# A change to a kernel

A Trainium2 kernel in raw Bass. Each change is traced through the code before it is run; then its result is given, and at the end why.

## The inputs

From the reference program:

~~~python
D_MODEL = 1024
BATCH = 1
SEQ = 1024
DEPTH = 1
D_MIX = D_MODEL
D_HGRN = D_MIX // 2
D_CONV = D_MIX - D_HGRN
HGRN_HEAD_DIM = 128
HGRN_HEADS = D_HGRN // HGRN_HEAD_DIM
CHUNK = 64
CONV_WIDTH = 31
CONV_PAD = CONV_WIDTH // 2
N_IN = 5 * D_HGRN + 2 * D_CONV
PEER_HEADS = 8
PEER_KEYS = 128
PEER_EXPERTS = PEER_KEYS * PEER_KEYS
PEER_TOPK = 16
PEER_DKEY = 256
PEER_HALF = PEER_DKEY // 2
PEER_BLOCK = 128
EPS = 1e-6
kernel_name = 'hgrn2_conformer_peer_hybrid_encoder'
_drawn_inputs = setup_inputs
def setup_inputs(seed: int = 0) -> dict:
    key = jax.random.key(seed)
    ks = jax.random.split(key, 24)
    nrm = jax.random.normal
    f32 = jnp.float32
    Dm = D_MODEL
    return {
        'x': nrm(ks[0], (BATCH, SEQ, Dm), f32),
        'c': nrm(ks[1], (BATCH, Dm), f32),
        'ada_w': nrm(ks[2], (DEPTH, Dm, 6 * Dm), f32) * (0.5 * Dm ** -0.5),
        'ada_b': nrm(ks[3], (DEPTH, 6 * Dm), f32) * 0.02,
        'norm_mix_g': 1.0 + 0.05 * nrm(ks[4], (DEPTH, Dm), f32),
        'w_in': nrm(ks[5], (DEPTH, Dm, N_IN), f32) * Dm ** -0.5,
        'lb_gamma_fwd': 0.1 * nrm(ks[6], (DEPTH + 1, D_HGRN), f32),
        'lb_gamma_bwd': 0.1 * nrm(ks[7], (DEPTH + 1, D_HGRN), f32),
        'hgrn_norm_g': 1.0 + 0.05 * nrm(ks[8], (DEPTH, D_HGRN), f32),
        'conv_w': nrm(ks[9], (DEPTH, CONV_WIDTH, D_CONV), f32) * CONV_WIDTH ** -0.5,
        'conv_b': 0.02 * nrm(ks[10], (DEPTH, D_CONV), f32),
        'conv_ln_g': 1.0 + 0.05 * nrm(ks[11], (DEPTH, D_CONV), f32),
        'conv_ln_b': 0.02 * nrm(ks[12], (DEPTH, D_CONV), f32),
        'w_out': nrm(ks[13], (DEPTH, D_MIX, Dm), f32) * D_MIX ** -0.5,
        'norm_ffn_g': 1.0 + 0.05 * nrm(ks[14], (DEPTH, Dm), f32),
        'peer_wq': nrm(ks[15], (DEPTH, Dm, PEER_HEADS * PEER_DKEY), f32) * Dm ** -0.5,
        'peer_keys1': nrm(ks[16], (DEPTH, PEER_KEYS, PEER_HALF), f32) * PEER_HALF ** -0.5,
        'peer_keys2': nrm(ks[17], (DEPTH, PEER_KEYS, PEER_HALF), f32) * PEER_HALF ** -0.5,
        'peer_u': nrm(ks[18], (DEPTH, PEER_EXPERTS, Dm), f32) * Dm ** -0.5,
        'peer_v': nrm(ks[19], (DEPTH, PEER_EXPERTS, Dm), f32),
        'final_ada_w': nrm(ks[20], (Dm, 2 * Dm), f32) * (0.5 * Dm ** -0.5),
        'final_ada_b': 0.02 * nrm(ks[21], (2 * Dm,), f32),
        'final_norm_g': 1.0 + 0.05 * nrm(ks[22], (Dm,), f32),
    }
def setup_inputs(seed=0):
    import zlib
    import numpy as np
    out = dict(_drawn_inputs(seed))
    spreads = {}
    factors = {'norm_mix_g': 2.798,
     'lb_gamma_fwd': 8.0,
     'lb_gamma_bwd': 8.0,
     'hgrn_norm_g': 3.813,
     'conv_b': 16.163,
     'conv_ln_g': 11.946,
     'conv_ln_b': 29.683,
     'norm_ffn_g': 3.073}
    for name, (base, spread) in spreads.items():
        noise = np.random.default_rng([zlib.crc32(name.encode()), seed]).standard_normal(out[name].shape)
        drawn = base * np.exp(spread * noise) if base else spread * noise
        out[name] = __import__('jax').numpy.asarray(drawn.astype(out[name].dtype))
    for name, factor in factors.items():
        out[name] = (out[name] * factor).astype(out[name].dtype)
    return out
~~~

## The kernel

This version passes the check below. Parts that the changes do not touch are left out, as marked.

~~~python
from contextlib import ExitStack
import numpy as np
import concourse.bass as bass
from concourse import mybir
F32 = mybir.dt.float32
BF16 = mybir.dt.bfloat16
F32R = mybir.dt.float32r
U32 = mybir.dt.uint32
I32 = mybir.dt.int32
ALU = mybir.AluOpType
ACT = mybir.ActivationFunctionType
AX = mybir.AxisListType
P = 128
T = 1024
D = 1024
DC = D // P
HALF = 512
# ... lines 18 to 45 left out
KB = 1024
BASE = 16512
R0 = BASE
F0 = BASE + 128 * KB
C0 = F0 + 72 * KB
# ... lines 51 to 86 left out
def step1(nc, m, io, sem):
    at = m.at
    x = at("s1_x", [P, DC, T], F32, F0)
    ada = at("s1_ada", [P, 2, DC, D], F32, R0 + 64 * KB)
    rows = at("s1_rows", [P, 2, D], F32, F0 + 62 * KB)
    sq = at("s1_sq", [P, 2, T], F32, F0 + 32 * KB)
    r = at("s1_r", [P, T], F32, F0 + 48 * KB)
    raw = at("s1_raw", [P, 2, T], F32, F0 + 40 * KB)
    lbt = at("s1_lbt", [P, 8, HEADS], F32, F0 + 61 * KB)
    col = m.col
    ctx = ExitStack()
    with ctx:
# ... lines 99 to 110 left out
        def _(sp):
            for k in range(DC):
                sp.dma_start(x[:, k, :], io["xT"][k]).then_inc(x_in[k], 16)
            for n in range(4):
                v, ks = n // 2, slice(n % 2 * 4, n % 2 * 4 + 4)
                sp.dma_start(ada[:, v, ks, :], io["ada"][v][:, ks, :]).then_inc(ada_in[n], 16)
# ... lines 117 to 120 left out
        def _(act):
# ... lines 122 to 138 left out
            for k in range(DC):
                act.wait_ge(y_ready, k + 1)
                act.activation(m.hn_hi[:, :, k, :], two(x[:, k, :]), ACT.Copy).then_inc(hi_ready, 1)
# ... lines 142 to 148 left out
        def _(pe):
# ... lines 150 to 158 left out
            for v in range(2):
                pe.wait_ge(ada_in[2 * v], 16)
                pe.wait_ge(ada_in[2 * v + 1], 16)
                for k in range(DC):
                    for h in range(2):
                        c = slice(h * HALF, (h + 1) * HALF)
# ... lines 165 to 174 left out
        def _(dve):
# ... lines 176 to 184 left out
            dve.tensor_scalar(r[:, :], ps_ss[:, :], 1.0 / D, EPS, ALU.mult, ALU.add)
# ... lines 186 to 188 left out
            for d in range(2):
                dve.tensor_tensor(lbt[:, d, :], lbt[:, 4 + 2 * d, :], lbt[:, 5 + 2 * d, :], ALU.add)
# ... lines 191 to 196 left out
            dve.tensor_scalar(m.omlb[:, :, :], m.lb[:, :, :], -1.0, 1.0, ALU.mult, ALU.add)
# ... lines 198 to 201 left out
            dve.tensor_tensor(m.mods[:, 0:2, :], ps_mod[:, :].rearrange("p (v k) -> p v k", v=2),
                              col("mod_b")[:, 0:2 * DC].rearrange("p (v k) -> p v k", v=2), ALU.add)
            dve.drain()
            dve.scalar_tensor_tensor(m.mods[:, 1, :], m.mods[:, 1, :], 1.0, col("g_mix"), ALU.add, ALU.mult)
            dve.drain()
            def remainder(k):
                dve.wait_ge(hi_ready, k + 1)
                dve.tensor_tensor(m.hn_lo[:, :, k, :], two(x[:, k, :]), m.hn_hi[:, :, k, :].bitcast(F32), ALU.subtract)
            for k in range(DC):
                dve.tensor_scalar(x[:, k, :], x[:, k, :], m.mods[:, 1, k:k + 1],
                                  m.mods[:, 0, k:k + 1], ALU.mult, ALU.add).then_inc(y_ready, 1)
# ... lines 213 to 242 left out
def project(pe, out, w_hi, w_lo, x_hi, x_lo, ks=range(DC), halves=range(2), first=0, last=DC - 1):
    for k in ks:
        for h in halves:
            c = slice(h * HALF, (h + 1) * HALF)
            pe.matmul(out[:, c], w_hi[:, k, :], x_hi[:, h, k, :], start=(k == first), stop=False)
            pe.matmul(out[:, c], w_hi[:, k, :], x_lo[:, h, k, :], start=False, stop=False)
        for h in halves:
            c = slice(h * HALF, (h + 1) * HALF)
            mm = pe.matmul(out[:, c], w_lo[:, k, :], x_hi[:, h, k, :], start=False, stop=(k == last))
    return mm
def head_inputs(m):
    h, W = Mem(), 4 * KB
    h.low = [m.at(f"head_low{d}", [P, T], F32, F0 + W * d) for d in range(2)]
    h.kk = [m.at(f"head_k{d}", [P, T], F32, F0 + W * (2 + d)) for d in range(2)]
    h.q, h.vT = (m.at(f"head_{n}", [P, T], F32, F0 + W * k) for n, k in (("q", 4), ("vT", 5)))
    return h
def step2(nc, m, io, sem):
    at, col = m.at, m.col
    A_SLOTS, A_PER = 5, 12
    head0 = m.head
    f = F0 + 28 * KB
# ... lines 264 to 268 left out
    e = R0 + 80 * KB
# ... lines 270 to 273 left out
    with ctx:
# ... lines 275 to 359 left out
        def _(pe):
            def ada_rows(items):
                for n in items:
# ... lines 363 to 366 left out
                    for h in range(2):
                        c = slice(h * HALF, (h + 1) * HALF)
# ... lines 369 to 374 left out
            for c in range(CONV_C):
                w.ready(pe, c, 0)
                pe.wait_ge(sig_ready, c + 1)
                project(pe, ps[0], w.hi[0], w.lo[0], m.hn_hi, m.hn_lo).then_inc(w.used, 1)
                w.ready(pe, c, 1)
                pe.wait_ge(glu_done, c + 1)
                project(pe, ps[1], w.hi[1], w.lo[1], m.hn_hi, m.hn_lo).then_inc(w.used, 1)
                ada_rows(range(c * A_PER, (c + 1) * A_PER))
            for n in range(4):
# ... lines 384 to 390 left out
                project(pe, ps[n % 2], w.hi[n % 2], w.lo[n % 2], m.hn_hi, m.hn_lo).then_inc(w.used, 1)
# ... lines 392 to 411 left out
        def _(dve):
# ... lines 413 to 417 left out
            for c in range(CONV_C):
# ... lines 419 to 422 left out
                dve.tensor_scalar(work[:, :], hp[:, 0:T], cw[:, c, 0:1], bias[:, c:c + 1], ALU.mult, ALU.add)
                for k in range(1, CONV_W):
                    dve.drain()
                    dst = work[:, :] if k < CONV_W - 1 else acc[:, c, :]
                    dve.scalar_tensor_tensor(dst, hp[:, k:k + T], cw[:, c, k:k + 1], work[:, :], ALU.mult, ALU.add)
                dve.drain().then_inc(conv_done, 1)
            dve.wait_ge(mod_ready, 1)
            dve.tensor_tensor(m.mods[:, 2:8, :], ps_var[:, 0:6 * DC].rearrange("p (v k) -> p v k", v=6),
                              col("mod_b")[:, 2 * DC:].rearrange("p (v k) -> p v k", v=6), ALU.add)
            dve.drain()
            for v, g in ((4, "g_ffn"), (7, "g_fin")):
                dve.scalar_tensor_tensor(m.mods[:, v, :], m.mods[:, v, :], 1.0, col(g), ALU.add, ALU.mult)
            dve.drain()
            dve.wait_ge(mu_ready, 1)
            for c in range(CONV_C):
                dve.scalar_tensor_tensor(acc[:, c, :], ps_mu[:, :], -1.0 / DCONV, acc[:, c, :], ALU.mult, ALU.add)
                dve.drain().then_inc(d_ready, 1)
            dve.wait_ge(var_ready, 1)
            dve.tensor_scalar(r[:, :], ps_var[:, :], 1.0 / DCONV, EPS, ALU.mult, ALU.add)
# ... lines 442 to 446 left out
def step3(nc, m, io, sem):
    at = m.at
    W = 4 * KB
    f = [F0 + n * W for n in range(18)]
# ... lines 451 to 457 left out
    e = R0 + 80 * KB
# ... lines 459 to 466 left out
    with ctx:
# ... lines 468 to 491 left out
        def allowed(quad, d):
            t0 = quad // 2 * CHUNK + (quad % 2 * 32 if d == 0 else 0)
            t1 = quad // 2 * CHUNK + (CHUNK if d == 0 else quad % 2 * 32 + 32)
            return slice(32 * quad, 32 * quad + 32), t0, t1
        def place(part, d, odd, i):
            first = odd if d == 0 else 1 - odd
            n = 4 * part + 2 * i + first
# ... lines 499 to 524 left out
        def _(pool):
# ... lines 526 to 535 left out
            for i, k in enumerate(FROM_DRAM):
                if i % 2 == 0:
                    pool.wait_ge(mix_hi, i + 1)
                    pool.tensor_tensor(m.hn_lo[:, :, k, :], two(raw[i][:, :]), m.hn_hi[:, :, k, :].bitcast(F32),
                                       ALU.subtract).then_inc(lo_pool, 1)
        @block.tensor
        def _(pe):
            def project_part(kind, h, ks):
                n = tile_of(kind, h)
                if 0 in ks:
# ... lines 546 to 548 left out
                mm = project(pe, ps[n % 2], w.hi[n % 2], w.lo[n % 2], m.hn_hi, m.hn_lo, ks)
                if DC - 1 in ks:
# ... lines 551 to 554 left out
            def recurrence(h):
# ... lines 556 to 590 left out
                for part in range(4):
                    for odd in range(2):
                        def products(out, j):
                            d = j // 2
                            n, c = place(part, d, odd, j % 2)
                            rows = slice(odd * CHUNK, (odd + 1) * CHUNK)
                            return pe.matmul(out, kt[d][rows, c // 2, :], vtok[rows, c // 2, :], start=True, stop=True)
                        batch(odd, products)
                    project_part("g", h, range(2 * part, 2 * part + 2))
                for b in range(2):
                    pe.wait_ge(pm_used[b], 9 * h + 8)
                for b in range(NB):
                    c = slice(b * P, (b + 1) * P)
                    pe.matmul(po[:, c], vtok[:, b, :], st[0][:, b, :], start=True, stop=False)
                    pe.matmul(po[:, c], vtok[:, b, :], st[1][:, b, :], start=False, stop=False)
                    for n in (2 * b, 2 * b + 1):
                        t = slice(n * CHUNK, (n + 1) * CHUNK)
# ... lines 608 to 627 left out
            def mix_part(k):
                for n in range(2):
                    mm = project(pe, ps[n], w.hi[n], w.lo[n], m.hn_hi, m.hn_lo, (k,), first=FROM_DRAM[0], last=HEADS - 1)
# ... lines 631 to 647 left out
        def _(act):
# ... lines 649 to 722 left out
            for h in range(HEADS):
# ... lines 724 to 747 left out
                if not nxt:
                    act.wait_ge(w.used, NT + 2)
                    for i, k in enumerate(FROM_DRAM):
                        act.wait_ge(mix_in[i], 16)
                        act.activation(m.hn_hi[:, :, k, :], two(raw[i][:, :]), ACT.Copy).then_inc(mix_hi, 1)
# ... lines 753 to 761 left out
            act.activation(m.hn_hi[:, :, HEADS - 1, :], two(o[:, :]), ACT.Copy).then_inc(mix_hi, 1)
            act.wait_ge(stored, 16 * (HEADS - 1))
        @block.vector
        def _(dve):
            chunks = lambda ap: ap.rearrange("p (n c) -> p n c", c=CHUNK)
            def prepare(h):
                for d in range(2):
# ... lines 769 to 776 left out
                    dve.tensor_tensor_scan(rev(qe[d][:, :], d), reset[:, :], rev(low[d][:, :], d), 0.0,
                                           ALU.mult, ALU.add)
# ... lines 779 to 800 left out
            for h in range(HEADS):
# ... lines 802 to 821 left out
                for part in range(4):
                    for odd in range(2):
                        dve.wait_ge(pm_ready[odd], 9 * h + 5 + part)
                    for j in range(4):
                        for d in range(2):
                            n = 4 * part + j
                            c = NCH - 1 - n if d else n
                            if n < NCH - 1:
                                slot = 2 * d + j // 2
                                dve.scalar_tensor_tensor(state[d][:, n + 1, :], state[d][:, n, :], dec[:, d, c:c + 1],
                                                         pm[c % 2][:, slot * P:(slot + 1) * P], ALU.mult, ALU.add)
# ... lines 833 to 835 left out
                if h + 1 == HEADS:
                    for i, k in enumerate(FROM_DRAM):
                        if i % 2:
                            dve.wait_ge(mix_hi, i + 1)
                            dve.tensor_tensor(m.hn_lo[:, :, k, :], two(raw[i][:, :]), m.hn_hi[:, :, k, :].bitcast(F32),
# ... lines 841 to 846 left out
                if h + 1 < HEADS:
                    prepare(h + 1)
                    for b in range(2):
                        dve.wait_ge(pm_ready[b], 9 * h + 9)
                        dve.tensor_scalar(r[:, b * HALF:(b + 1) * HALF], pm[b][:, :], 1.0 / P, EPS, ALU.mult, ALU.add)
# ... lines 852 to 854 left out
            dve.tensor_tensor(m.hn_lo[:, :, HEADS - 1, :], two(o[:, :]), m.hn_hi[:, :, HEADS - 1, :].bitcast(F32),
                              ALU.subtract).then_inc(lo_dve, 1)
def step4(nc, m, io, sem):
    at = m.at
    h1 = at("s4_h1", [P, DC, T], F32, F0)
    x = m.next_x
    sq = at("s4_sq", [P, 2, T], F32, F0 + 56 * KB)
    y = at("s4_y", [P, DC, T], F32, R0 + 80 * KB)
    r = at("s4_r", [P, T], F32, F0 + 64 * KB)
    ctx = ExitStack()
    with ctx:
# ... lines 866 to 886 left out
        def _(act):
# ... lines 888 to 898 left out
            for k in range(DC):
                act.wait_ge(xn_ready, k + 1)
                act.activation(m.hn_hi[:, :, k, :], two(y[:, k, :]), ACT.Identity, bias=m.mods[:, 3, k:k + 1])\
# ... lines 902 to 907 left out
        def _(pe):
# ... lines 909 to 919 left out
            for k in range(2, DC):
                w.ready(pe, k // 2, k % 2)
                pe.wait_ge(h1_ready, k - 1)
                project(pe, ps[k % 2], w.hi[k % 2], w.lo[k % 2], m.hn_hi, m.hn_lo).then_inc(w.used, 1)
# ... lines 924 to 929 left out
        def _(dve):
            for k in range(DC):
                dve.wait_ge(w.used, k + 3)
                dve.wait_ge(x_in[k % 2], 16 * (k // 2 + 1))
                dve.scalar_tensor_tensor(h1[:, k, :], ps[k % 2][:, :], m.mods[:, 2, k:k + 1], x[:, k % 2, :],
                                         ALU.mult, ALU.add).then_inc(h1_ready, 1)
# ... lines 936 to 938 left out
            def remainder(k):
                dve.wait_ge(y_hi, k + 1)
                dve.scalar_tensor_tensor(m.hn_lo[:, :, k, :], two(y[:, k, :]), m.mods[:, 3, k:k + 1],
                                         m.hn_hi[:, :, k, :].bitcast(F32), ALU.add, ALU.subtract)
# ... lines 943 to 950 left out
def step5(nc, m, io, sem):
    at = m.at
    q = [at(f"s5_q{s}", [P, HALF], F32, F0 + s * 4 * KB) for s in range(2)]
    sc = at("s5_sc", [P, 2, SPARSE, KEYS], F32, F0 + 8 * KB)
    ctx = ExitStack()
    with ctx:
        w = Weights(m, sem, "s5w", raw_weights(m, "s5w", F0 + 16 * KB))
# ... lines 958 to 980 left out
        def _(pe):
            w.begin(pe)
            pe.sem_inc(q_ready, 2)
            with pe.Fori(0, PH) as h:
                for s in range(2):
                    w.ready(pe, h, s)
                    pe.wait_ge(q_ready, h * 2 + s + 1)
                    project(pe, ps[s], w.hi[s], w.lo[s], m.hn_hi, m.hn_lo, halves=(0,)).then_inc(w.used, 1)
# ... lines 989 to 1022 left out
        def _(dve):
            dve.sem_inc(sc_taken, 2)
            for h in range(PH):
# ... lines 1026 to 1032 left out
                for step in range(PICK_STEPS):
                    pick_step(dve, [(m.picks[i], h, 0, sc[:, :, RANKED[i], :]) for i in range(MADE_PICKS)], step)
# ... lines 1035 to 1044 left out
        self.key = buffer("key", [P, 2 * PH, TOPK], U32)
        self.rep = [[buffer(f"rep{v}{s}", [P, KEYS]) for s in range(2)] for v in range(2)]
        self.cand = [buffer(f"cand{v}", [P, CANDS]) for v in range(2)]
        self.cand2 = [buffer(f"cand2{v}", [P, CANDS]) for v in range(2)]
        self.best = buffer("best", [P, PH, TOPK])
        self.place = buffer("place", [P, PH, TOPK], U32)
PICK_STEPS = 6
def pick_step(dve, lanes, step):
    if step == 0:
        for pk, h, v, sc in lanes:
            for n in range(2):
                dve.max(out=pk.val[:, 2 * h + n, 0:8], in_=sc[:, n, :])
    elif step == 1:
        for pk, h, v, sc in lanes:
            for n in range(2):
                best = pk.val[:, 2 * h + n, 0:8]
                dve.max_index(pk.key[:, 2 * h + n, 0:8], best, sc[:, n, :])
                dve.match_replace(out=pk.rep[v][n][:, :], in_to_replace=best, in_values=sc[:, n, :], imm_value=LOWEST)
    elif step == 2:
        for pk, h, v, sc in lanes:
            for n in range(2):
                dve.max(out=pk.val[:, 2 * h + n, 8:16], in_=pk.rep[v][n][:, :])
    elif step == 3:
        for pk, h, v, sc in lanes:
            for n in range(2):
                dve.max_index(pk.key[:, 2 * h + n, 8:16], pk.val[:, 2 * h + n, 8:16], pk.rep[v][n][:, :])
            at = 0
            for a0, a1, nb in CAND_RANGES:
                na = a1 - a0
                dve.tensor_tensor(pk.cand[v][:, at:at + na * nb].rearrange("p (a b) -> p a b", a=na),
                                  pk.val[:, 2 * h, a0:a1].unsqueeze(2).broadcast_to([P, na, nb]),
                                  pk.val[:, 2 * h + 1, 0:nb].unsqueeze(1).broadcast_to([P, na, nb]), ALU.add)
                at += na * nb
    elif step == 4:
        for pk, h, v, sc in lanes:
            dve.max(out=pk.best[:, h, 0:8], in_=pk.cand[v][:, :])
        dve.drain()
        for pk, h, v, sc in lanes:
            dve.max_index(pk.place[:, h, 0:8], pk.best[:, h, 0:8], pk.cand[v][:, :])
            dve.match_replace(out=pk.cand2[v][:, :], in_to_replace=pk.best[:, h, 0:8], in_values=pk.cand[v][:, :],
                              imm_value=LOWEST)
    else:
        for pk, h, v, sc in lanes:
            dve.max(out=pk.best[:, h, 8:16], in_=pk.cand2[v][:, :])
        dve.drain()
        for pk, h, v, sc in lanes:
# ... lines 1091 to 1097 stand in the diff
RING = 8
SIDE = 2
SIDE_ROWS = 40
def wanted(m):
    if m < SPARSE * P:
        return "u", m // P, m % P
    m -= SPARSE * P
    first = (SIDE_ROWS, 0, 0, 0)
    for rounds, blocks, skip in ((V_LEAD, 3, (0, 0, 0)), (P - SIDE_ROWS - V_LEAD, 4, (V_LEAD, V_LEAD, V_LEAD, 0))):
        if m < rounds * blocks:
            i, b = divmod(m, blocks)
            return "v", b, first[b] + skip[b] + i
        m -= rounds * blocks
    if m < 3 * SIDE_ROWS:
        i, b = divmod(m, 3)
        return "v", 1 + b, P - SIDE_ROWS + i - (V_LEAD if b == 2 else 0)
# ... lines 1114 to 1121 stand in the diff
def hot_batches(n):
    return [(a, r) for a in range(len(DENSE)) for r in range(16) if hot_tile(a, r) == n]
def rank_tile(i, x):
    if i < MADE_PICKS:
        return 4 - QT + x - 24
    return RANK_AT + (i - MADE_PICKS) * RANK_TILES + x * RANK_TILES // 32
def rank_steps(n):
    return [(i, x) for i in range(1, len(RANKED)) for x in range(24 if i < MADE_PICKS else 0, 32) if rank_tile(i, x) == n]
# ... lines 1130 to 1136 stand in the diff
def step6(nc, m, io, sem):
    at = m.at
    UR = 4
    VG, VR = 4, 2
    CR = 8
    GR = 6
    WG = 8
    slot = [at(f"s6_slot{s}", [P, D], F32, (R0, R0 + 32 * KB, F0 + 64 * KB)[s // 4] + 4 * KB * (s % 4)) for s in range(RING + SIDE)]
    hB = at("s6_hB", [P, SPARSE, D], F32, R0 + 80 * KB)
    sc = [at(f"s6_sc{s}", [P, 2 * PH, KEYS], F32, R0 + (96, 54)[s] * KB) for s in range(2)]
    eq = at("s6_eq", [P, TOPK, P], BF16, R0 + 48 * KB)
    diag = [at(f"s6_diag{s}", [P, P], F32, R0 + 52 * KB + 512 * s) for s in range(4)]
    wb = [at(f"s6_wb{s}", [P, KEYS, WT], F32, F0 + 16 * KB * s) for s in range(2)]
    hot2 = [at(f"s6_hot2{s}", [P, 4, KEYS, 2], BF16, F0 + 32 * KB + 8 * KB * s) for s in range(2)]
    hotw = [[at(f"s6_hotw{s}{x}", [P, 4, KEYS, 2], BF16, F0 + (34 + 8 * s + 2 * x) * KB) for x in range(3)] for s in range(2)]
    hot1 = [at(f"s6_hot1{s}", [P, 4, KEYS, 2], BF16, F0 + (48, 60)[s] * KB) for s in range(2)]
    gst = [at(f"s6_gst{s}", [P, HALF], F32, F0 + 50 * KB + 2 * KB * s) for s in range(2)]
    sd = [at(f"s6_sd{s}", [P, NB - SPARSE, KEYS], F32, F0 + 32 * KB + 2 * KB * s) for s in range(2)]
    ut = [at(f"s6_ut{s}", [P, DC, P], F32, R0 + 64 * KB + 4 * KB * s) for s in range(UR)]
    hn = at("s6_hn", [P, DC, HALF], F32, R0 + 16 * KB)
    ct = at("s6_ct", [P, CR, HALF], F32, R0 + 48 * KB)
    vt = [at(f"s6_vt{s}", [P, VG, D], F32, F0 + 4 * VG * KB * s) for s in range(VR)]
    gr = [at(f"s6_gr{s}", [P, 2, HALF], F32, (R0 + 96 * KB if s < 2 else R0 + 8 * KB) + 4 * KB * s) for s in range(GR)]
    wr = [at(f"s6_wr{s}", [P, HALF // WT, WG, WT], F32, (R0 + 104 * KB, F0 + 32 * KB)[s]) for s in range(2)]
    end = 0
    def small(name, shape, dt=F32):
        nonlocal end
        t = at(f"s6_{name}", shape, dt, end)
        end += -(-int(np.prod(shape[1:])) * (2 if dt == BF16 else 4) // 32) * 32
        return t
    end = R0 + 117 * KB + 512
    half = [small(f"half{s}", [P, P], U32) for s in range(2)]
# ... lines 1169 to 1175 stand in the diff
    norm = small("norm", [P, 2, PH])
    share = [small(f"share{b}", [P, P]) for b in range(SPARSE)]
    row = [small(f"row{b}", [P, P], U32) for b in range(SPARSE)]
    assert end <= R0 + 128 * KB
    end = F0 + 54 * KB
    dot = [small(f"dot{b}", [P, P]) for b in range(SPARSE)]
    iota2 = small("iota2", [P, KEYS, 2], BF16)
    keyT = [small(f"keyT{s}", [P, P], BF16) for s in range(2)]
    wT = [small(f"wT{x}", [P, P], BF16) for x in range(2)]
    rest = small("rest", [P, 2, P])
    keyf = small("keyf", [P, 2, TOPK * PH, 2], BF16)
    assert end <= F0 + 59 * KB + 512
    ctx = ExitStack()
    with ctx:
        pu = ctx.enter_context(nc.psum_tensor("s6_pu", [P, 2, HALF], F32))
        pw = ctx.enter_context(nc.psum_tensor("s6_pw", [P, 2, HALF], F32))
        ph = ctx.enter_context(nc.psum_tensor("s6_ph", [P, D], F32))
        py = ctx.enter_context(nc.psum_tensor("s6_py", [P, D], F32))
        landed = [sem(f"s6_landed{s}") for s in range(RING + SIDE)]
        taken, side_done = sem("s6_taken"), sem("s6_side_done")
        row_ready, ranked = sem("s6_row_ready"), sem("s6_ranked")
        sc_in, sc_used = [sem(f"s6_sc_in{s}") for s in range(2)], sem("s6_sc_used")
        ex_in, ex_out = sem("s6_ex_in"), sem("s6_ex_out")
        h_turned, h_kept = sem("s6_h_turned"), sem("s6_h_kept")
        gelu_dot, coef_ready, diag_ready = sem("s6_gelu_dot"), sem("s6_coef_ready"), sem("s6_diag_ready")
        y_taken, y_turned, y_out = sem("s6_y_taken"), sem("s6_y_turned"), sem("s6_y_out")
        u_in = [sem(f"s6_u_in{s}") for s in range(UR)]
        hn_ready, u_done, gelu_done = sem("s6_hn_ready"), sem("s6_u_done"), sem("s6_gelu_done")
        g_stored = [sem(f"s6_g_stored{s}") for s in range(2)]
        w_stored = [sem(f"s6_w_stored{s}") for s in range(2)]
        sd_made, sd_taken, sd_stored = sem("s6_sd_made"), sem("s6_sd_taken"), [sem(f"s6_sd_stored{s}") for s in range(2)]
        hot_ready, hot1_ready, later_ready = sem("s6_hot_ready"), sem("s6_hot1_ready"), sem("s6_later_ready")
        pw_full = [sem(f"s6_pw_full{s}") for s in range(2)]
        pw_free = [sem(f"s6_pw_free{s}") for s in range(2)]
        v_in = [sem(f"s6_v_in{s}") for s in range(VR)]
        g_in = [sem(f"s6_g_in{s}") for s in range(GR)]
        w_in = [sem(f"s6_w_in{s}") for s in range(2)]
        product = sem("s6_product")
        v_done, made, kept = sem("s6_v_done"), sem("s6_made"), sem("s6_kept")
        h1_in = sem("s6_h1_in")
        block = ctx.enter_context(nc.Block())
        w4 = m.w.rearrange("c p (k t) -> p c k t", t=WT)
        UNITS = 33
        number = {wanted(i): i for i in range(SPARSE_OPS)}
        UNTIL_V = sparse_by(KEYS - 1)
        def sparse_by_v(n):
            return min(SPARSE_OPS, UNTIL_V + -(-(n + 1) * (SPARSE_OPS - UNTIL_V) // (KEYS - 2)))
        @block.sync
        def _(sp):
            for n in range(-QT, KEYS):
                i = n + QT
                if i >= UR:
# ... lines 1228 to 1236 stand in the diff
                            sp.wait_ge(sc_used, i - MADE_PICKS - 1)
                        sp.dma_start(sc[i % 2][:, :, :], m.scores[RANKED[i]]).then_inc(sc_in[i % 2], 16)
            def load_w(g):
                if g == 0:
                    for s in range(2):
                        sp.wait_ge(w_stored[s], 16 * (HALF // WT) // 2)
                    sp.wait_ge(ranked, len(DENSE))
                    sp.wait_ge(row_ready, SPARSE)
                elif g >= 2:
                    sp.wait_ge(product, WG * (g - 1))
                sp.dma_start(wr[g % 2][:, :, :, :], w4[:, :, WG * g:WG * g + WG, :]).then_inc(w_in[g % 2], 16)
            def load_g(p):
                for s in range(2):
                    sp.wait_ge(g_stored[s], 16 * (p + 1))
                if p == 0:
                    sp.wait_ge(sc_used, len(RANKED) - MADE_PICKS)
                elif p == 2:
                    sp.wait_ge(u_done, QT + KEYS)
                elif p >= GR:
                    sp.wait_ge(product, 2 * (p - GR + 1))
                sp.dma_start(gr[p % GR][:, :, :], m.g[2 * p:2 * p + 2].rearrange("a p t -> p a t")).then_inc(g_in[p % GR], 16)
            def load_v(n):
                if n >= VR:
                    sp.wait_ge(v_done, VG * (n - VR + 1))
                sp.dma_start(vt[n % VR][:, :, :], io["v_tiles"][n]).then_inc(v_in[n % VR], 16)
            load_g(0)
            load_g(1)
            load_w(0)
            for n in range(VR):
                load_v(n)
            for p in range(2, GR):
                load_g(p)
            load_w(1)
            for n in range(KEYS - VG * VR):
                if n % VG == VG - 1:
                    load_v(n // VG + VR)
                if n % 2 == 0 and n // 2 + GR < KEYS // 2:
                    load_g(n // 2 + GR)
                if n % WG == 3 and n // WG + 2 < KEYS // WG:
                    load_w(n // WG + 2)
            sp.wait_ge(v_done, KEYS)
            sp.dma_start(m.h1_back[:, :, :], m.h1.rearrange("k p t -> p k t")).then_inc(h1_in, 16)
            sp.wait_ge(h1_in, 16)
        @block.gpsimd
        def _(pool):
            def gather(s, kind, b, j):
                pool.indirect_dma_start(out=slot[s][:, :], out_offset=None, in_=io[kind],
                                        in_offset=bass.IndirectOffsetOnAxis(ap=row[b][:, j:j + 1], axis=0))\
                    .then_inc(landed[s], 16)
            def fetch(i):
                kind, b, j = wanted(i)
                if j == 0:
                    pool.wait_ge(row_ready, b + 1)
                if i >= RING:
                    pool.wait_ge(taken, i - RING + 1)
                gather(i % RING, kind, b, j)
            def fetch_side(j):
# ... lines 1294 to 1299 stand in the diff
                for i in range(asked, sparse_by(n + 1)):
                    fetch(i)
                    asked = i + 1
                for j in range(SIDE_ROWS):
                    if side_tile(j) == n + 1:
                        fetch_side(j)
            for i in range(asked, SPARSE_OPS):
                fetch(i)
        @block.tensor
        def _(pe):
            def turn_h(b, out):
                t = slice(b * P, (b + 1) * P)
                for k in range(DC):
                    d = slice(k * P, (k + 1) * P)
                    pe.matmul(out[:, d], m.hn_hi[:, 0, k, t], m.turn[:, :], start=True, stop=False)
                    mm = pe.matmul(out[:, d], m.hn_lo[:, 0, k, t], m.turn[:, :], start=False, stop=True)
                mm.then_inc(h_turned, 1)
            def u_tile(n):
                i = n + QT
                pe.wait_ge(u_in[n % UR], 16 * (i // UR + 1))
                if i >= 2:
                    pe.wait_ge(gelu_done, i - 1)
                for k in range(DC):
                    mm = pe.matmul(pu[:, n % 2, :], ut[n % UR][:, k, :], hn[:, k, :],
                                   start=(k == 0), stop=(k == DC - 1))
                mm.then_inc(u_done, 1)
            def dense_scores(i):
                pe.wait_ge(gelu_done, i + 1)
                if i >= 2:
                    pe.wait_ge(sd_taken, i - 1)
                for b in range(NB - SPARSE):
                    c = slice(b * P, (b + 1) * P)
                    mm = pe.matmul(pw[:, i % 2, c], gst[i % 2][:, c], m.keysT[:, i % 2, :], start=True, stop=True)
                mm.then_inc(sd_made, 1)
            def open_unit(unit):
                if unit < 2:
                    pe.wait_ge(sd_taken, QT - 1 + unit)
                else:
                    pe.wait_ge(pw_free[unit % 2], unit // 2)
            def turn_picks(a):
                unit = UNITS * a
                open_unit(unit)
                pe.wait_ge(ranked, a + 1)
                for v in range(3):
                    mm = pe.transpose(pw[:, unit % 2, v * P:(v + 1) * P], pick[a % 2][:, v, :], m.ident[:, :])
                mm.then_inc(pw_full[unit % 2], 1)
            def place_batch(a, r):
                n = 16 * a + r
                pe.wait_ge(hot_ready, n + 1)
                pe.wait_ge(later_ready, n + 1)
                for h in range(2):
                    unit = UNITS * a + 1 + 2 * r + h
                    open_unit(unit)
                    for j in range(4):
                        q, t = 2 * h + j // 2, j % 2
                        for x in range(3):
                            mm = pe.matmul(pw[:, unit % 2, j * P:(j + 1) * P], hot2[n % 2][:, q, :, t],
                                           hotw[n % 2][x][:, q, :, t], start=(x == 0), stop=(x == 2))
                    mm.then_inc(pw_full[unit % 2], 1)
            def add_side(j):
                s = RING + j % SIDE
                pe.wait_ge(landed[s], 16 * (j // SIDE + 1))
                pe.wait_ge(diag_ready, j + 1)
                for h in range(2):
                    c = slice(h * HALF, (h + 1) * HALF)
                    mm = pe.matmul(py[:, c], diag[j % 4][:, :], slot[s][:, c], start=(j == 0), stop=(j == SIDE_ROWS - 1))
                mm.then_inc(side_done, 1)
            turn_h(3, pu[:, :, :].rearrange("p a t -> p (a t)"))
            turn_h(2, pw[:, :, :].rearrange("p a t -> p (a t)"))
# ... lines 1369 to 1375 stand in the diff
                    dense_scores(n + QT - 1)
                for a in range(len(DENSE)):
                    if n == HOT_AT[a] - 2:
                        turn_picks(a)
                for a, r in hot_batches(n - 2):
                    place_batch(a, r)
                for j in range(SIDE_ROWS):
                    if side_tile(j) == n:
                        add_side(j)
            def bank(c):
                return (pw[:, 0, :], pw[:, 1, :], pu[:, 0, :], pu[:, 1, :], py[:, 0:HALF], py[:, HALF:D],
                        ph[:, 0:HALF], ph[:, HALF:D])[c]
            for s in range(2):
                pe.wait_ge(pw_free[s], UNITS * len(DENSE) // 2)
            for n in range(KEYS):
                pe.wait_ge(v_in[n // VG % VR], 16 * (n // (VG * VR) + 1))
                pe.wait_ge(product, n + 1)
                for c in range(DC):
                    if n == 0:
                        if c == 2:
                            pe.wait_ge(gelu_done, QT + KEYS)
                        elif c == 4:
                            pe.wait_ge(y_taken, 1)
                        elif c == 6:
                            pe.wait_ge(taken, number["u", SPARSE - 1, P - 1] + 1)
                    mm = pe.matmul(bank(c), vt[n // VG % VR][:, n % VG, c * P:(c + 1) * P], ct[:, n % CR, :],
                                   start=(n == 0), stop=(n == KEYS - 1))
                    if n == KEYS - 1:
                        mm.then_inc(made, 1)
                if n < KEYS - 1:
                    mm.then_inc(v_done, 1)
            pe.drain().then_inc(v_done, 1)
            pe.wait_ge(kept, DC)
            for b in range(SPARSE):
                if b == 0:
                    pe.wait_ge(taken, SPARSE_OPS)
                if b >= 2:
                    pe.wait_ge(y_out, b - 1)
                for k in range(DC):
                    out = (pu if k < 4 else pw)[:, b % 2, k % 4 * P:(k % 4 + 1) * P]
                    mm = pe.transpose(out, hB[:, b, k * P:(k + 1) * P], m.ident[:, :])
                mm.then_inc(y_turned, 1)
        @block.scalar
        def _(act):
            def gelu_tile(n):
                act.wait_ge(u_done, QT + n + 1)
                if n >= 2:
                    act.wait_ge(g_stored[n % 2], 16 * (n // 2))
                else:
                    act.wait_ge(sd_made, QT + n - 1)
                act.activation(gst[n % 2][:, :], pu[:, n % 2, :], ACT.Gelu).then_inc(gelu_done, 1)
                act.wait_ge(gelu_done, QT + n + 1)
# ... lines 1428 to 1442 left out
            def softmax(i):
                b = RANKED[i]
# ... lines 1445 to 1494 left out
            for n in range(-QT, KEYS):
                if n < 0:
                    dense_query(n + QT)
                else:
                    gelu_tile(n)
                if -QT < n <= 0:
                    take_scores(n + QT - 1)
                for i in range(1, len(RANKED)):
                    if n == rank_tile(i, 24) + 1:
# ... lines 1504 to 1535 left out
        def _(dve):
            def weights(i):
                b = RANKED[i]
                w = share[b][:, :] if b < SPARSE else pick[DENSE.index(b) % 2][:, 2, :]
                return w.rearrange("p (h j) -> p h j", h=PH)
            def pair_of(i):
                b = RANKED[i]
                return pair if b < SPARSE else pick[DENSE.index(b) % 2]
            def places(i):
                pk = m.picks[i % MADE_PICKS]
# ... lines 1546 to 1552 left out
                dve.tensor_copy(part[2][:, :], flat)
                dve.drain().then_inc(ex_in, 1)
                for s in range(2):
                    dve.tensor_copy(part[s][:, :], half[s][:, :])
                dve.drain()
                a, x, p, y = (t[:, :] for t in part)
                dve.tensor_scalar(a, a, -1.0, 0.0, ALU.add, ALU.max)
                dve.drain()
                dve.scalar_tensor_tensor(a, x, -6.0, a, ALU.add, ALU.max)
                dve.drain()
                dve.scalar_tensor_tensor(a, p, -48.0, a, ALU.add, ALU.max)
                dve.drain()
                dve.tensor_scalar(x, a, 8.0, 8.0, ALU.mult, ALU.add)
                dve.tensor_scalar(y, a, 4.0, 24.0, ALU.mult, ALU.add)
# ... lines 1567 to 1569 left out
                dve.scalar_tensor_tensor(y, a, 48.0, y, ALU.add, ALU.min)
# ... lines 1571 to 1575 left out
            def ranked_key(i, s, step):
# ... lines 1577 to 1585 left out
                else:
                    for n in (8, 4, 2):
                        dve.tensor_tensor(eq[:, 0:n, :], eq[:, 0:n, :], eq[:, n:2 * n, :], ALU.add)
                        dve.drain()
                    dve.tensor_tensor(pair_of(i)[:, s, :], eq[:, 0, :], eq[:, 1, :], ALU.add)
                dve.drain()
            def normalise(i):
                dve.wait_ge(ex_out, i + 1)
                dve.tensor_reduce(norm[:, 0, :], weights(i), AX.X, ALU.add)
# ... lines 1595 to 1598 left out
                if RANKED[i] in DENSE:
# ... lines 1600 to 1602 left out
            def rows(i):
                dve.scalar_tensor_tensor(row[RANKED[i]][:, :], pair[:, 0, :], float(KEYS), pair[:, 1, :],
                                         ALU.mult, ALU.add).then_inc(row_ready, 1)
            def ranking(i, x):
                if x < 3 * PH:
                    if x == 0:
                        dve.wait_ge(sc_in[i % 2], 16 * ((i - MADE_PICKS) // 2 + 1))
                    pair, step = divmod(x, PICK_STEPS)
                    pick_step(dve, [(m.picks[i % MADE_PICKS], h, h % 2, sc[i % 2][:, 2 * h:2 * h + 2, :])
                                    for h in (2 * pair, 2 * pair + 1)], step)
                elif x == 24:
                    if i >= MADE_PICKS:
# ... lines 1615 to 1618 left out
                else:
                    if RANKED[i] not in DENSE:
# ... lines 1621 to 1645 left out
                    dve.wait_ge(pw_full[unit % 2], unit // 2 + 1)
                dve.tensor_tensor(hot1[n % 2][:, :, :, :], keys, spread(keyT[0]), ALU.is_equal).then_inc(hot1_ready, 1)
                dve.tensor_tensor(hot2[n % 2][:, :, :, :], keys, spread(keyT[1]), ALU.is_equal)
                dve.drain()
                dve.tensor_tensor(hotw[n % 2][0][:, :, :, :], hot1[n % 2][:, :, :, :], spread(wT[0]), ALU.mult)
                dve.drain().then_inc(hot_ready, 1)
            def coefficients(b):
                dve.wait_ge(gelu_dot, b + 1)
                dve.tensor_tensor(dot[b][:, :], dot[b][:, :], share[b][:, :], ALU.mult)
                if b == 0:
                    dve.drain().then_inc(coef_ready, 1)
                else:
                    dve.drain()
            def sparse(i):
                kind, b, j = wanted(i)
                s = slot[i % RING][:, :]
                if kind == "u":
                    if j == 0:
                        if b == 0:
                            dve.wait_ge(h_turned, SPARSE)
                        else:
                            dve.wait_ge(h_kept, 3)
                            dve.wait_ge(taken, number["u", b - 1, P - 1] + 1)
                            dve.tensor_copy(ph[:, :], hB[:, b, :])
                            dve.drain()
                    dve.wait_ge(landed[i % RING], 16 * (i // RING + 1))
                    dve.scalar_tensor_tensor(s, s, 1.0, ph[:, :], ALU.mult, ALU.mult,
                                             accum_out=dot[b][:, j:j + 1]).then_inc(taken, 1)
                    return
                y = hB[:, b, :]
                if j == 0:
                    coefficients(b)
                if b == 0 and j == SIDE_ROWS:
                    dve.wait_ge(y_taken, 1)
                dve.wait_ge(landed[i % RING], 16 * (i // RING + 1))
                if j == 0:
                    dve.tensor_scalar(y, s, dot[b][:, j:j + 1], None, ALU.mult).then_inc(taken, 1)
                else:
                    if j > (0 if b else SIDE_ROWS):
                        dve.wait_ge(taken, number["v", b, j - 1] + 1)
                    dve.scalar_tensor_tensor(y, s, dot[b][:, j:j + 1], y, ALU.mult, ALU.add).then_inc(taken, 1)
            def product_of(i):
                dve.wait_ge(g_in[i // 2 % GR], 16 * (i // (2 * GR) + 1))
                dve.wait_ge(w_in[i // WG % 2], 16 * (i // (2 * WG) + 1))
                if i >= CR:
                    dve.wait_ge(v_done, i - CR + 1)
# ... lines 1692 to 1704 stand in the diff
                steps = rank_steps(n)
                todo = sparse_by(n) - done
                for k in range(8):
                    for i, x in steps[k:k + 1]:
                        ranking(i, x)
                    if k < todo:
                        sparse(done)
                        done += 1
                        if done == P + 8:
                            coefficients(0)
                for a in range(len(DENSE)):
                    if n == HOT_AT[a] - 1:
                        take_picks(a)
                for a, r in hot_batches(n):
                    one_hots(a, r)
            LEAD = 6
            dve.wait_ge(side_done, SIDE_ROWS)
            for i in range(LEAD):
                product_of(i)
            for n in range(KEYS):
                if n + LEAD < KEYS:
                    product_of(n + LEAD)
                while done < sparse_by_v(n):
                    sparse(done)
                    done += 1
def step8(nc, m, io, sem):
    at, y = m.at, m.y
    h1 = m.h1_back
    sq = at("s8_sq", [P, 2, T], F32, R0)
    r = at("s8_r", [P, T], F32, R0 + 8 * KB)
    ctx = ExitStack()
    with ctx:
        ps_ss = ctx.enter_context(nc.psum_tensor("s8_ss", [P, T], F32))
        h2_ready, sq_ready, sq_used, ss_ready, inv, root, xn_ready, done, stored = (
            sem(f"s8_{n}") for n in ("h2", "sqr", "squ", "ss", "inv", "root", "xn", "done", "st"))
        block = ctx.enter_context(nc.Block())
        @block.sync
        def _(sp):
            for k in range(DC):
                sp.wait_ge(done, k + 1)
                sp.dma_start(two(io["out"][k]), y[:, :, k, :]).then_inc(stored, 16)
            sp.wait_ge(stored, 16 * DC)
        @block.scalar
        def _(act):
            for k in range(DC):
# ... lines 1750 to 1769 left out
        def _(dve):
            for k in range(DC):
                dve.scalar_tensor_tensor(y[:, :, k, :], y[:, :, k, :], m.mods[:, 5, k:k + 1], two(h1[:, k, :]), ALU.mult,
                                         ALU.add).then_inc(h2_ready, 1)
            dve.wait_ge(ss_ready, 1)
            dve.tensor_scalar(r[:, :], ps_ss[:, :], 1.0 / D, EPS, ALU.mult, ALU.add)
# ... lines 1776 to 1781 left out
def encoder_layer(nc, io, out, steps=7, scratch="Internal"):
    m = Mem()
    m.at = lambda name, shape, dt, off: nc.alloc_sbuf_tensor_at(name, shape, dt, offset=off)
# ... lines 1785 to 1804 left out
    m.hn_hi = m.at("hn_hi", [P, 2, DC, HALF], F32R, R0)
    m.hn_lo = m.at("hn_lo", [P, 2, DC, HALF], F32R, R0 + 32 * KB)
    m.w_hi = [m.at(f"w_hi{s}", [P, DC, P], F32R, R0 + 64 * KB + s * 8 * KB) for s in range(2)]
    m.w_lo = [m.at(f"w_lo{s}", [P, DC, P], F32R, R0 + 68 * KB + s * 8 * KB) for s in range(2)]
    m.head = head_inputs(m)
    m.picks = [Picks(m, R0 + 104 * KB + 6144 * s, s) for s in range(MADE_PICKS)]
    m.h1_back = m.at("h1_back", [P, DC, T], F32, F0)
    m.y = m.at("y", [P, 2, DC, HALF], F32, R0 + 48 * KB)
# ... lines 1813 to 1870 left out
~~~

## The check

Each version is built for the chip and then run in the instruction-level simulator with its race detector on. The run must end, and the outputs must be finite and agree with the reference within bounds. A version can fail by a data race, a semaphore race, a deadlock, NaN or inf, wrong values, a read of memory that it has not written, or a refusal by the build. The simulator fills memory that was never written with NaN and refuses most reads of bytes that still belong to an earlier tile. The race detector takes semaphore waits and drains, with what follows from them, as order. Queue order serves between TensorE's matmuls and transposes, except in the row-tile case below; on another engine it does not order a compute instruction's write after an earlier compute instruction's read, whatever the distance. It also counts as data races, when nothing orders them, two engines on one PSUM bank and 32-partition quadrant, reads included; two matmuls from different row tiles of one tiling mode into one bank and quadrant; and two Pool instructions in which different Q7 cores both read or both write the same 16 partitions, the cores being counted from each operand's start partition. A wait on an engine's compute instruction covers its earlier compute instructions. Most reads of SBUF or PSUM bytes last written under another tensor's name are refused, padding included.

## Change 1, to the kernel above

~~~diff
--- before.py
+++ after.py
@@ -1091,7 +1091,7 @@
             dve.max_index(pk.place[:, h, 8:16], pk.best[:, h, 8:16], pk.cand2[v][:, :])
     dve.drain()
 SPARSE = 4
-RANKED = (0, 1, 4, 2, 5, 6, 3, 7)
+RANKED = (0, 1, 2, 4, 5, 6, 3, 7)
 MADE_PICKS = 2
 QT = 2 * PH
 DENSE = (4, 5, 6, 7)
@@ -1114,8 +1114,8 @@
     return "v", 3, P - V_LEAD + m - 3 * SIDE_ROWS
 V_LEAD = 6
 SPARSE_OPS = 2 * SPARSE * P - SIDE_ROWS
-RANK_AT, RANK_TILES = 2, 17
-HOT_AT, HOT_TILES = (24, 55, 80, 106), (26, 22, 22, 16)
+RANK_AT, RANK_TILES = -9, 17
+HOT_AT, HOT_TILES = (28, 54, 79, 101), (20, 20, 18, 17)
 SIDE_AT, SIDE_TILES = 26, 74
 def hot_tile(a, r):
     return HOT_AT[a] + r * HOT_TILES[a] // 16
@@ -1130,7 +1130,7 @@
 def sparse_by(n):
     tenths = 0
     for t in range(-QT, n + 1):
-        tenths += 45 if t < RANK_AT else 42 if t < 22 else 32 if t < 104 else 43 if t < 123 else 50
+        tenths += 42 if t < 2 else 33 if t < 30 else 35 if t < 93 else 43 if t < 118 else 39
     return tenths // 10
 def side_tile(j):
     return SIDE_AT + j * SIDE_TILES // SIDE_ROWS
@@ -1169,7 +1169,7 @@
     halff = [small(f"halff{s}", [P, P], BF16) for s in range(2)]
     pair = small("pair", [P, 2, P])
     assert end <= R0 + 120 * KB
-    part = [at(f"s6_part{s}", [P, P], F32, R0 + 62 * KB + 512 * s) for s in range(4)]
+    part = [at(f"s6_part{s}", [P, P], F32, F0 + 62 * KB + 512 * s) for s in range(4)]
     end = R0 + 120 * KB
     count = small("count", [P, TOPK, 2], BF16)
     pick = [small(f"pick{s}", [P, 3, P]) for s in range(2)]
@@ -1228,9 +1228,9 @@
                     sp.wait_ge(u_done, i - UR + 1)
                 sp.dma_start(ut[n % UR][:, :, :], io["wq"][i] if n < 0 else io["u_tiles"][n]).then_inc(u_in[n % UR], 16)
                 for i in range(MADE_PICKS, len(RANKED)):
-                    if n == (UR if i < MADE_PICKS + 2 else rank_tile(i - 2, 24) + UR):
-                        if i == MADE_PICKS:
-                            sp.wait_ge(hn_ready, 1)
+                    if n == (UR - QT if i == MADE_PICKS else UR if i == MADE_PICKS + 1 else rank_tile(i - 2, 24) + UR):
+                        if i == MADE_PICKS + 1:
+                            sp.wait_ge(hn_ready, 2)
                             for s in range(2):
                                 sp.wait_ge(sd_stored[s], 16 * QT // 2)
                         elif i >= MADE_PICKS + 2:
@@ -1294,6 +1294,10 @@
                 if j >= SIDE:
                     pool.wait_ge(side_done, j - SIDE + 1)
                 gather(RING + j % SIDE, "v", 0, j)
+            for n in range(2):
+                ks = slice(n * DC // 2, (n + 1) * DC // 2)
+                pool.tensor_tensor(hn[:, ks, :], m.hn_hi[:, 1, ks, :].bitcast(F32), m.hn_lo[:, 1, ks, :].bitcast(F32), ALU.add)\
+                    .then_inc(hn_ready, 1)
             pool.wait_ge(h_turned, SPARSE)
             asked = 0
             for n in range(-QT, KEYS):
@@ -1369,7 +1373,7 @@
             turn_h(1, py)
             turn_h(0, ph)
             pe.wait_ge(h_kept, 3)
-            pe.wait_ge(hn_ready, 1)
+            pe.wait_ge(hn_ready, 2)
             for n in range(-QT, KEYS):
                 u_tile(n)
                 if -QT < n <= 0:
@@ -1692,13 +1696,13 @@
                 parts = lambda ap: ap.rearrange("p (c t) -> p c t", t=WT)
                 dve.tensor_tensor(parts(ct[:, i % CR, :]), parts(gr[i // 2 % GR][:, i % 2, :]),
                                   wr[i // WG % 2][:, :, i % WG, :], ALU.mult).then_inc(product, 1)
-            dve.tensor_tensor(hn[:, :, :], m.hn_hi[:, 1, :, :].bitcast(F32), m.hn_lo[:, 1, :, :].bitcast(F32), ALU.add)\
-               .then_inc(hn_ready, 1)
             for t in range(2):
                 dve.tensor_copy(count[:, :, t], m.iota[:, 0:TOPK])
                 dve.tensor_copy(iota2[:, :, t], m.iota[:, :])
             dve.drain()
             for x in range(24, 32):
+                if x == 25:
+                    dve.wait_ge(hn_ready, 1)
                 ranking(0, x)
             done = 0
             for n in range(-QT, KEYS):
~~~

### Trace

1. The hunks in order.
   - `RANKED` becomes (0,1,2,4,5,6,3,7): blocks 2 and 4 swap ranks.
   - `RANK_AT` goes from 2 to -9. `HOT_AT` and `HOT_TILES` are new.
   - `sparse_by` has new rates.
   - `part[0..3]` moves from R0+62 KB to F0+62 KB.
   - SP loads `sc` for rank 2 at tile -12 with no extra wait. Rank 3 loads at tile 4 after `hn_ready` 2 and `sd_stored`.
   - Pool gets two `tensor_tensor` adds making `hn`, each raising `hn_ready`.
   - PE waits for `hn_ready` 2.
   - DVE loses its `hn` add and gains a wait for `hn_ready` 1 at x == 25.

2. Are the Pool adds legal and complete? With DC = 8, `ks` is 0:4, then 4:8. `hn` is R0+16..32 KB, exactly `hn_hi[:, 1]`, so each add is in place, element on element. The second add reads only chunks 4..7, which the first did not write under the name `hn`. All operands are in SBUF and start at partition 0, so each Q7 core stays in its own 16 partitions; the Trainium skill (GPSIMD Engine Reference) forbids Pool only PSUM here. The adds wait for nothing in this block, and PE takes both before `u_tile(-16)`. `turn_h` reads only half 0. This closes.

3. Who overwrites `hn_lo[:, 1]` (R0+48..64 KB, 2 KB a chunk) while Pool reads it? `eq` is 48..52, chunks 0 and 1, covered by add 1. `diag` is 52..54, chunk 2, also add 1. `sc[1]` is 54..62, chunks 3 to 6, needing both adds. The old `part` was chunk 7. DVE waits for `hn_ready` 1 before x = 25, and the `eq` lines shown are in `ranked_key`. The call at x = 24 goes through partly omitted lines; the printed ones touch `part` and `half`. `sc[1]` is first loaded for rank 3, after `wait_ge(hn_ready, 2)`. `diag` first serves tile 26, far behind PE's wait for 2. No printed access races.

4. Is F0+62..64 KB free? `hot1[1]` is F0+60..62, the small tiles end by 59.5, `slot[8]` starts at 64, `gst` is 50..54, `vt` ends at 32 and `wr[1]` at 48. Four `part` tiles of 512 bytes end exactly at 64. Step 4's `sq` covers F0+56..64, so nothing kept from before then lives there. Each `part` in the printed lines is written before it is read. Closed.

5. The early load of `sc[0]`: at n = -12, rank 2 is block 2. Is `m.scores[2]` already in DRAM? Blocks 4..7 come from `dense_scores` in this step, and blocks 2 and 3 are sparse, made in step 5, whose `sc` has SPARSE blocks; its store lines are left out. Block 4, the first dense one, is rank 3 and still waits for `sd_stored`. `sc[0]` is R0+96..104; `hB` ends at 96, picks begin at 104, and `gr[0..1]` come after `sc_used` 6. No early user exists.

6. Does DVE deadlock at n = -9 in `ranking(2, 0)`, which waits for `sc_in[0]` >= 16? SP at -12 (tile index 4) waits for `u_done` 1, which needs `hn_ready` 2 from Pool and `h_kept` 3. Neither printed dependency needs DVE's tile -9. The wait ends.

7. Ranks 1 and 2 now overlap. Rank 1 x = 24..31 runs at tiles -12..-5, and rank 2 x = 0,1 at -9. Rank 1 uses `picks[1]`, rank 2 `picks[0]`. `picks[0]` was last used by rank 0, whose x = 24..31, with `normalise` waiting for `ex_out`, precede the loop. The buffers `eq`, `keyf`, `half` and `part` belong to x >= 24; rank 2 reaches x = 24 at -9+12 = 3. `pick_step` ends in a drain and so does `ranked_key`. Steps per tile are at most 3, below the limit of 8.

8. Later loads: rank 4 at tile 7 needs `sc_used` 1 from DVE tile 3; rank 5 at 24, rank 6 at 41, rank 7 at 58. Each needs a DVE tile about four earlier. Counts are i-3, so the right slot is released.

9. Dense timing: ranks 3, 4, 5, 7 end at tiles 24, 41, 58, 92. `turn_picks` is at 26, 52, 77, 99, all later. The last one-hots are at 46, 72, 95, 116 and PE places two tiles later: 48, 74, 97, 118. Each is before the next turn (52, 77, 99), so PSUM units stay in order, and 118 is inside the loop. `pick[0]` is reused by rank 5 x >= 24 at tile 54, after `take_picks(0)` at 27; `pick[1]` at 88, after 53. HOT_TILES >= 16 keeps one batch a tile. Closed.

10. Row order: sparse ranks still give blocks 0,1,2,3, as `row_ready` b+1 demands. Rows of block 2 end at tile 7; operation 256 is at tile 55. Block 3 ends at tile 75. `sparse_by` in tenths is 1680 at 29 and 3885 at 92, so operation 384 falls at tile 91. No starvation.

11. Sum of `sparse_by(127)`: 18·42+28·33+63·35+25·43+10·39 = 5350, so 535. PE needs `taken` 512 at c = 6; 535 covers it. Operation 512 (v, block 0, j 40) falls at tile 122; it waits for `y_taken`, while the last side row is PE tile 98 and no printed PE wait after 118 needs DVE in the loop. No cycle there.

12. `coefficients(0)` at done = 136: tile 19 ends at 135, so it runs in tile 20 after step k = 0, (3,23), and before (3,24), which raises `ex_in`. ScalarE takes softmax 3 at tile 21. Could the ScalarE `gelu_dot` come after that softmax? That would be a deadlock. The placing lines are left out. Operation 127 is done at tile 17, so an activation placed by `sparse_by` would fall before tile 21. Open, with no printed line making it fail.

13. Tail: `load_w(0)` covers the picks region only after `ranked` 4 and `row_ready` 4, finished by tile 92. `ct` over `eq` and `sc[1]` is written by DVE after the loop, as before, with drains between.

14. Weighing: the riskiest new access is `eq` over the `hn_lo` bytes Pool reads, closed by `dve.wait_ge(hn_ready, 1)` and the move of `part` off chunk 7. The early `sc[0]` load is matched by making rank 2 a sparse block. What remains is the unseen place of `gelu_dot`. The forecast is a pass.

Verdict before the run: it passes the check (chance of passing: 82 in 100).

### Result

The version passed the check. It also gave the right result on a Trainium2 chip.

## Why change 1 passed

A near version failed with a data race:

~~~text
RaceCondition: Single-core race (core 0)
WRITE(s6_part2_5839) without proper synchronization with prior op READ(hn_lo_62) which is Pool instruction #79, but this WRITE is only synchronized with Pool instructions through #78.
Prior Instruction I-6517 :  PL TensorTensor out=[dt.float32@s6_hn_5820_set:[[4096, 128], [1, 4096]]] in=[dt.float32@hn_hi_61_set+4096:[[8192, 128], [1, 4096]], dt.float32@hn_lo_62_set+4096:[[8192, 128], [1, 4096]]] op=AluOpType.add  update:S[s6_hn_ready]++1
Current Instruction I-17894 : DVE TensorCopy out=[dt.float32@s6_part2_5839_set:[[128, 128], [1, 128]]] in=[dt.uint32@pk0_place_84_set:[[128, 128], [1, 128]]] 
~~~

From that version to this one:

~~~diff
--- before.py
+++ after.py
@@ -1116,5 +1116,5 @@
 SPARSE_OPS = 2 * SPARSE * P - SIDE_ROWS
 RANK_AT, RANK_TILES = -9, 17
-HOT_AT, HOT_TILES = (30, 54, 78, 100), (22, 22, 20, 18)
+HOT_AT, HOT_TILES = (28, 54, 79, 101), (20, 20, 18, 17)
 SIDE_AT, SIDE_TILES = 26, 74
 def hot_tile(a, r):
@@ -1170,5 +1170,5 @@
     pair = small("pair", [P, 2, P])
     assert end <= R0 + 120 * KB
-    part = [at(f"s6_part{s}", [P, P], F32, R0 + 62 * KB + 512 * s) for s in range(4)]
+    part = [at(f"s6_part{s}", [P, P], F32, F0 + 62 * KB + 512 * s) for s in range(4)]
     end = R0 + 120 * KB
     count = small("count", [P, TOPK, 2], BF16)
@@ -1231,5 +1231,5 @@
                     if n == (UR - QT if i == MADE_PICKS else UR if i == MADE_PICKS + 1 else rank_tile(i - 2, 24) + UR):
                         if i == MADE_PICKS + 1:
-                            sp.wait_ge(hn_ready, 1)
+                            sp.wait_ge(hn_ready, 2)
                             for s in range(2):
                                 sp.wait_ge(sd_stored[s], 16 * QT // 2)
@@ -1295,6 +1295,8 @@
                     pool.wait_ge(side_done, j - SIDE + 1)
                 gather(RING + j % SIDE, "v", 0, j)
-            pool.tensor_tensor(hn[:, :, :], m.hn_hi[:, 1, :, :].bitcast(F32), m.hn_lo[:, 1, :, :].bitcast(F32), ALU.add)\
-                .then_inc(hn_ready, 1)
+            for n in range(2):
+                ks = slice(n * DC // 2, (n + 1) * DC // 2)
+                pool.tensor_tensor(hn[:, ks, :], m.hn_hi[:, 1, ks, :].bitcast(F32), m.hn_lo[:, 1, ks, :].bitcast(F32), ALU.add)\
+                    .then_inc(hn_ready, 1)
             pool.wait_ge(h_turned, SPARSE)
             asked = 0
@@ -1372,5 +1374,5 @@
             turn_h(0, ph)
             pe.wait_ge(h_kept, 3)
-            pe.wait_ge(hn_ready, 1)
+            pe.wait_ge(hn_ready, 2)
             for n in range(-QT, KEYS):
                 u_tile(n)
~~~

The easiest place to break is `ranking(0, 24)`. DVE runs it before the new `dve.wait_ge(hn_ready, 1)`, which stands at `x == 25`. Its printed lines write `part[2]` and then the other `part` tiles while Pool may still be reading `hn_lo[:, 1]`, R0+48 to R0+64 KB.

The near version kept `part` at `R0 + 62 * KB`, which is chunk 7 of that half. Its message names exactly this pair: Pool I-6517 reading `hn_lo`, and DVE I-17894, the `TensorCopy` from `pk0_place` into `s6_part2`, which is ordered only after Pool instruction #78, not after this read, #79. This version places `part` at `F0 + 62 * KB`, which ends at F0+64 KB, clear of the printed s6 tiles.

The split alone would not have helped, because the second add still reads chunk 7. It only lets DVE go on after chunks 0 to 3. That covers `eq` on chunks 0 and 1, while PE and the SP load of `sc[1]` wait for 2.

Before the change, the add was a DVE instruction, followed by `dve.drain()` ahead of `ranking(0, x)`. The deciding rule is that engines are ordered only by waits and what follows from them. It comes from the check's text and the message, and the skill's architecture page agrees.

The trace in hindsight. The forecast was right. Step 3 decided it, with step 4: it put the old `part` on chunk 7, saw that x = 24 runs before the wait and touches `part`, and step 4 found the new place free. Step 14 names both the wait and the move. Recounted and confirmed: tiles 3, 24, 41, 58 and 92, the last one-hots at 46, 72, 95 and 116, the total of 535, and operation 512 at tile 122. Step 3 rested on left-out lines for x = 24 and for the writer of `diag`, step 5 for the store of block 2's scores, and step 12 for the place of `gelu_dot`. Step 4 inferred from step 4's `sq` that nothing older lives there. The pass settles these for this version, and the chip run gave the right result.

To carry over. When a read moves from one engine to another, list every tile laid over the bytes it reads, and check that each writer comes after a wait on the new reader. Include writes that stand just before the newly placed wait.
